# A change to a kernel

A Trainium2 kernel in Tile. Each change is traced through the code before it is run; then its result is given, and at the end why.

## The inputs

From the reference program:

~~~python
D_MODEL = 1024
BATCH = 1
SEQ = 128
DEPTH = 2
DEC_BATCH = 1
DEC_SEQ = 256
PAST_LEN = 128
GRID_W = 64
N_MIXERS = 2
N_DELTA = (DEPTH + 1) // 2
N_ATTN = DEPTH // 2
DN_DK = 128
DN_DV = 128
DN_HEADS = D_MODEL // DN_DK
DN_CONV = 3
DN_CHUNK = 64
DN_KD = DN_HEADS * DN_DK
DN_VD = DN_HEADS * DN_DV
DN_QKV = 2 * DN_KD + DN_VD
DN_PROJ = DN_QKV + DN_VD + 4 * DN_HEADS
AT_HEAD_DIM = 64
AT_HEADS = D_MODEL // AT_HEAD_DIM
AT_KV_HEADS = AT_HEADS // 4
AT_GROUPS = AT_HEADS // AT_KV_HEADS
AT_WINDOW = 128
AT_QBLK = 128
AT_PROJ = (AT_HEADS + 2 * AT_KV_HEADS) * AT_HEAD_DIM
ROPE_BASE = 10000.0
FFN_DIM = ((8 * D_MODEL // 3 + 127) // 128) * 128
FFN_CONV = 3
EPS = 1e-6
kernel_name = "hybrid_deltanet_swa_diffusion_step"
F32 = jnp.float32
_drawn_inputs = setup_inputs
def setup_inputs(seed: int = 0) -> dict:
    key = jax.random.key(seed)
    ks = jax.random.split(key, 24)
    nrm = lambda k, s, sc: jax.random.normal(k, s, F32) * sc
    D = D_MODEL
    return {
        "x_prompt": nrm(ks[0], (BATCH, SEQ, D), 1.0),
        "x_sample": nrm(ks[1], (DEC_BATCH, DEC_SEQ, D), 1.0),
        "state_delta": nrm(ks[2], (DEC_BATCH, N_DELTA, 2, DN_HEADS, DN_DK, DN_DV), 0.2),
        "cache_k": nrm(ks[3], (DEC_BATCH, N_ATTN, PAST_LEN, AT_KV_HEADS, AT_HEAD_DIM), 1.0),
        "cache_v": nrm(ks[4], (DEC_BATCH, N_ATTN, PAST_LEN, AT_KV_HEADS, AT_HEAD_DIM), 1.0),
        "c": nrm(ks[5], (DEC_BATCH, D), 1.0),
        "c_ctx": nrm(ks[6], (D,), 1.0),
        "w_ada": nrm(ks[7], (DEPTH, D, 6 * D), 0.5 * D ** -0.5),
        "b_ada": nrm(ks[8], (DEPTH, 6 * D), 0.02),
        "norm_g": 1.0 + nrm(ks[9], (DEPTH, 4, D), 0.1),
        "dn_w_in": nrm(ks[10], (N_DELTA, D, DN_PROJ), D ** -0.5),
        "dn_conv_w": nrm(ks[11], (N_DELTA, DN_CONV, DN_QKV), DN_CONV ** -0.5),
        "dn_a_log": jnp.log(jax.random.uniform(ks[12], (N_DELTA, 2, DN_HEADS), F32, 1.0, 16.0)),
        "dn_dt_bias": jax.random.uniform(ks[13], (N_DELTA, 2, DN_HEADS), F32, -4.6, -2.3),
        "dn_onorm_g": 1.0 + nrm(ks[14], (N_DELTA, DN_DV), 0.1),
        "dn_w_out": nrm(ks[15], (N_DELTA, DN_VD, D), DN_VD ** -0.5),
        "at_w_qkv": nrm(ks[16], (N_ATTN, D, AT_PROJ), D ** -0.5),
        "at_sink": nrm(ks[17], (N_ATTN, AT_HEADS), 0.5),
        "at_w_o": nrm(ks[18], (N_ATTN, AT_HEADS * AT_HEAD_DIM, D), (AT_HEADS * AT_HEAD_DIM) ** -0.5),
        "ffn_w_up": nrm(ks[19], (DEPTH, D, 2 * FFN_DIM), D ** -0.5),
        "ffn_conv_w": nrm(ks[20], (DEPTH, FFN_CONV, 2 * FFN_DIM), FFN_CONV ** -0.5),
        "ffn_conv_b": nrm(ks[21], (DEPTH, 2 * FFN_DIM), 0.02),
        "ffn_w_down": nrm(ks[22], (DEPTH, FFN_DIM, D), FFN_DIM ** -0.5),
    }
def setup_inputs(seed=0):
    import zlib
    import numpy as np
    out = dict(_drawn_inputs(seed))
    spreads = {}
    factors = {'at_sink': 8.0, 'ffn_conv_b': 5.424}
    for name, (base, spread) in spreads.items():
        noise = np.random.default_rng([zlib.crc32(name.encode()), seed]).standard_normal(out[name].shape)
        drawn = base * np.exp(spread * noise) if base else spread * noise
        out[name] = __import__('jax').numpy.asarray(drawn.astype(out[name].dtype))
    for name, factor in factors.items():
        out[name] = (out[name] * factor).astype(out[name].dtype)
    return out
~~~

## The kernel

This version passes the check below. Parts that the changes do not touch are left out, as marked.

~~~python
import math
from collections import deque
from contextlib import ExitStack
import numpy as np
import concourse.bass as bass
import concourse.bacc as bacc
import concourse.tile as tile
from concourse import mybir
from concourse.bass_utils import run_bass_kernel_spmd
F32 = mybir.dt.float32
F32R = mybir.dt.float32r
BF16 = mybir.dt.bfloat16
# ... lines 13 to 16 left out
NTOK = 384
# ... lines 18 to 31 left out
NB = 3
# ... lines 33 to 45 left out
ZD = 1
# ... lines 47 to 58 left out
class Event:
    def __init__(self):
        self.time, self.waiters = None, []
class Slots:
    def __init__(self, items=()):
        self.items = deque((i, 0.0) for i in items)
        self.waiters = []
class Task:
# ... lines 67 to 70 left out
    def prio(self):
        return self.urgency() if callable(self.urgency) else self.urgency
class Sched:
# ... lines 74 to 76 left out
        self.eng, self.start, self.cost, self.acts, self.bw, self.seq = None, 0.0, 0.0, [], 0.0, 0
        self.work = {}
    def spawn(self, gen, prio):
        t = Task(gen, prio)
        self.acts.append(lambda end: self._begin(t, end))
        return t.done
    def set(self, ev):
        self.acts.append(lambda end: self._set(ev, end))
    def put(self, slots, *items):
        for i in items:
            self.acts.append(lambda end, i=i: self._put(slots, i, end))
# ... lines 88 to 95 left out
    def dma(self, nbytes):
        self.use("Q", DQ)
        beg = max(self.start + self.cost + DL1, self.bw)
        self.bw = beg + max(DMIN, nbytes / (DBW * 1e3))
        ev = Event()
        ev.time = self.bw + DL2
        return ev
# ... lines 103 to 106 left out
        ev.time = time
# ... lines 108 to 110 left out
        ev.waiters = []
    def _put(self, slots, item, time):
        slots.items.append((item, time))
        slots.waiters.sort(key=lambda w: w[0].prio)
# ... lines 115 to 121 left out
    def _advance(self, t, val):
        granted = self.eng is not None
        while True:
# ... lines 125 to 151 left out
            if isinstance(req, Event):
                if req.time is None:
                    req.waiters.append(t)
                    return
                t.ready = max(t.ready, req.time + HOP)
            else:
                slots, n = req
                if len(slots.items) < n or any(w[0].prio <= t.prio for w in slots.waiters):
                    slots.waiters.append((t, n))
# ... lines 161 to 163 left out
    def run(self):
# ... lines 165 to 167 left out
        while True:
# ... lines 169 to 174 left out
            for t in self.pending:
                prio = t.prio
# ... lines 177 to 186 left out
class Engine:
    def __init__(self, sched, letter, eng):
        self.sched, self.letter, self.eng, self.table = sched, letter, eng, None
    def __getattr__(self, name):
        f = getattr(self.eng, name)
        def call(out, *a, lag=False, **k):
            n = math.prod(out.shape[1:])
            if self.letter == "A":
                columns = sum(w in k and not isinstance(k[w], float) for w in ("scale", "bias"))
                cost = n / 1200 + (0.155 if name == "copy" else 0.19) + 0.07 * columns + 0.19 * ("accum_out" in k)
                if name == "activation" and a[1] in TABLES and a[1] != self.table:
                    self.table, cost = a[1], cost + 1.28
            elif self.letter == "V":
                cost = n / 960 + {"scalar_tensor_tensor": 0.21, "tensor_tensor_reduce": 0.29}.get(name, 0.15)
            elif k.get("op") == ALU.pow:
                cost = 0.5 + 0.16 * n
            else:
                cost = 0.15 + n / (1000 if name == "memset" else 400)
            self.sched.use(self.letter, cost + (SAME[self.letter] if lag else 0.0))
            return f(out, *a, **k)
        return call
class Net:
    def __init__(self, ctx, tc, ins, outs):
# ... lines 210 to 212 left out
        self.s, self.mode = Sched(), (4, 4)
        self.A, self.V, self.G = (Engine(self.s, l, e) for l, e in (("A", nc.scalar), ("V", nc.vector), ("G", nc.gpsimd)))
        self.cp = ctx.enter_context(tc.tile_pool(name="const", bufs=1))
        ps = ctx.enter_context(tc.tile_pool(name="ps", bufs=1, space=bass.MemoryType.PSUM))
        self.dp = ctx.enter_context(tc.tile_pool(name="dram", bufs=1, space=bass.MemoryType.DRAM))
        banks = [ps.tile([128, 512], F32, name=f"bank{n}") for n in range(8)]
        self.pj, self.bk = Slots(banks[:3]), Slots(banks[3:])
# ... lines 220 to 222 left out
        self.x = c("x", [128, 3, D])
        self.hhi = c("hhi", [128, KD, NTOK], F32R)
        self.hlo = c("hlo", [128, KD, NTOK], F32R)
        self.raws = Slots([c(f"raw{n}", [128, 1024]) for n in range(RB)])
        self.ws = Slots([tuple(c(f"w{p}{n}", [128, 1024], F32R) for p in ("hi", "lo")) for n in range(WB)])
        self.loaded, self.wready = Slots(), Slots()
        self.junk = c("junk", [128, 512], BF16)
# ... lines 230 to 236 stand in the diff
            cost = max(0.114, n / 2400 + 0.0133) if k == 128 else n / 2400 + 0.093
        elif "tile_position" in kw:
            cost = n / 2400
        elif k == 128 and m == 128:
# ... lines 241 to 247 stand in the diff
        self.mode = mode
        self.s.use("P", cost)
    def tr(self, out, src, ident):
        self.nc.tensor.transpose(out, src, ident)
        self.pe(0.11, (4, 4))
    def dma(self, out, src):
        ev = self.s.dma(4 * math.prod(out.shape))
        self.nc.sync.dma_start(out=out, in_=src)
        return ev
    def load(self, out, src):
        yield "Q"
        ev = self.dma(out, src)
        yield ev
    def power(self, out, src, half):
        self.G.tensor_tensor(out, src, half[:, :math.prod(out.shape[1:])], op=ALU.pow)
    def t_load(self):
        while self.wsrc:
            yield from self.load_tiles(1)
    def load_tiles(self, n):
        for _ in range(n):
            raw = yield self.raws, 1
            yield "Q"
            self.s.put(self.loaded, (raw, self.dma(raw, self.wsrc.pop(0))))
    def t_split(self):
        for _ in range(self.nw):
# ... lines 273 to 277 left out
            yield from self.split(raw, *w)
# ... lines 279 to 281 left out
        if not any(item is o for o in self.once):
# ... lines 283 to 290 left out
        bank = yield (self.pj if m < 3 else self.bk), 1
# ... lines 292 to 310 left out
        self.V.tensor_tensor(lo, src, hi.bitcast(F32), op=ALU.subtract)
# ... lines 312 to 321 left out
        bank = yield self.pj, 1
# ... lines 323 to 371 left out
        csil, self.ident = c("csil", [128, 2, KD]), c("ident", [128, 128])
# ... lines 373 to 375 left out
        ev = self.dma(csil, i["c_both"])
# ... lines 377 to 379 left out
        for n, tiles in enumerate((2, 0, 2, 0, 2, 0, 0, 0)):
# ... lines 381 to 392 left out
        ev = self.dma(self.tri, i["k_tri"])
# ... lines 394 to 413 left out
        for l, n, half in self.msrc:
# ... lines 415 to 468 left out
    def mod_first(self, g):
# ... lines 470 to 472 left out
        bank = yield self.bk, 1
        for half in range(nk):
# ... lines 475 to 489 left out
        bank = yield self.bk, 1
# ... lines 491 to 495 left out
        src = bank[:, 0:4 * nk].rearrange("p (q f s) -> p q s f", q=2, s=2)
# ... lines 497 to 500 left out
        self.V.scalar_tensor_tensor(dst, dst, 1.0, gcol, op0=ALU.add, op1=ALU.mult)
# ... lines 502 to 532 left out
        ev = self.dma(self.adram[l][w].rearrange("s (f d) -> (s f) d", f=8), ab[16:32])
# ... lines 534 to 542 left out
        ev = self.dma(self.gdram[l][w].rearrange("s (f d) -> (s f) d", f=8), r)
# ... lines 544 to 551 left out
        hi, lo, one = tiles
# ... lines 553 to 589 left out
    def t_block(self, b, c):
        t, prio = self.stat[b], 1 + 0.1 * b
# ... lines 592 to 627 left out
    def t_quarter(self, b, g, c):
        s = 0 if b == 0 else 1
        yield c["shift"][1]
        bank = yield self.bk, 1
        pv = bank.rearrange("p (k t) -> p k t", k=4)
        yield "P"
        n = 8 * s + 4 * g
        one = c["shift"][0][2][:, n:n + 4].unsqueeze(2).to_broadcast([128, 4, 128])
# ... lines 636 to 649 left out
        self.V.tensor_tensor(lo, pv, hi.bitcast(F32), op=ALU.subtract)
        self.s.put(self.bk, bank)
        self.s.set(c["rg"][b][g])
    def t_first(self, b):
# ... lines 654 to 663 left out
        for g in range(2):
# ... lines 665 to 669 left out
            pv = bank.rearrange("p (k t) -> p k t", k=4)
# ... lines 671 to 713 left out
    def tm(self, act, ready, plan, l, w, tail, nxt, hook=None):
# ... lines 715 to 718 left out
        full = {k: Event() for k in uses}
# ... lines 720 to 796 left out
    def ffn(self, l, nxt):
        tc = self.tc
        with tc.tile_pool(name=f"ffn{l}", bufs=1) as pool:
# ... lines 800 to 840 left out
    def t_gates(self, bank, pool):
        i, V, A = self.i, self.V, self.A
        al, ev = self.al
# ... lines 844 to 847 left out
        bank = yield self.bk, 1
        pt = bank[:, :96].rearrange("p (b c) -> p b c", b=3)
# ... lines 850 to 863 left out
        V.tensor_scalar(x0, x, 0.0, None, op0=ALU.max)
# ... lines 865 to 868 left out
        V.tensor_scalar(z, y, 2.0, None, op0=ALU.add)
        V.reciprocal(z, z)
        V.tensor_tensor(z, z, y, op=ALU.mult)
        V.tensor_tensor(z2, z, z, op=ALU.mult)
# ... lines 873 to 875 left out
        V.scalar_tensor_tensor(q, q, 1.0, z, op0=ALU.add, op1=ALU.mult)
        V.scalar_tensor_tensor(q, q, 2.0, x0, op0=ALU.mult, op1=ALU.add)
# ... lines 878 to 884 left out
        for b in range(3):
            for d in range(2):
                self.mm(gcp[:, b, 8 * d:8 * d + 8], self.tri[:, d, :], gv[:, b, d, :], start=True, stop=True)
        self.mm(pg[:, 48:96], self.ones, g.rearrange("p b c -> p (b c)"), start=True, stop=True)
        self.gd = self.dp.tile([8, 2, NTOK], F32, name="gcdram")
# ... lines 890 to 896 left out
        V.tensor_tensor(self.ekl, tot, self.gc, op=ALU.subtract)
# ... lines 898 to 903 left out
        self.s.set(self.decays)
        for e in evs:
            yield e
        yield "Q"
        ev = self.dma(self.gd, grow)
        yield ev
        self.s.set(self.gated)
    def t_grow(self, gv, grow, d):
        bank = yield self.bk, 1
        pr = bank[:8, :NTOK].rearrange("p (b t) -> p b t", b=3)
        yield "P"
        for b in range(3):
            self.mm(pr[:, b, :], gv[:, b, d, :], self.tri[:, d, :], start=True, stop=True)
        yield "V"
        self.V.tensor_copy(grow[:, d, :], bank[:8, :NTOK])
        self.s.put(self.bk, bank)
# ... lines 920 to 956 stand in the diff
                    self.mod_goal = GOALS[0]
                if which == 0:
                    hs[h] = yield self.hslots, 1
                    hs[h]["ev"] = [Event() for _ in range(3)]
                    s.spawn(self.t_state(h, hs[h]), 5)
                bank = yield from self.fm()
                if which == 3:
                    s.spawn(self.t_z(h, bank, odone[h][0]), 4)
                else:
                    s.spawn(self.t_in(h, which, bank, hs[h]), 4)
                    if which == 2:
                        chains.append(s.spawn(self.t_chain(h, hs[h]), 1 + 0.1 * h))
            def hook():
# ... lines 970 to 972 left out
                pp = late.enter_context(tc.tile_pool(name="dn3", bufs=1))
                self.t512 = Slots([pp.tile([128, 512], F32, name=f"y{n}") for n in range(6)])
                yield "Q"
                self.load_x()
                self.lend(*[pp.tile([128, 4, 512], F32, name=f"adb{n}") for n in range(4)])
                return pp
# ... lines 979 to 1003 stand in the diff
        t["sev"] = self.dma(t["S"][:, 1, 1, :], self.i["state_delta"][1, h])
    def t_z(self, h, bank, done):
        yield self.gated
        yield "A"
        if h not in self.written:
            self.gateh.add(h)
            self.A.activation(self.oact[:, h, :], bank[:, :NTOK], AF.Silu)
            self.free_bank(bank)
            return
        self.A.activation(bank[:, :NTOK], bank[:, :NTOK], AF.Silu)
        yield "V"
        self.V.tensor_tensor(self.oact[:, h, :], self.oact[:, h, :], bank[:, :NTOK], op=ALU.mult)
        self.free_bank(bank)
        self.s.set(done)
    def t_in(self, h, which, bank, t):
# ... lines 1019 to 1021 left out
        yield from self.conv(u, bank, self.cw_dn[:, 3 * h + which, :], None)
        yield "A"
        self.A.activation(u, u, AF.Silu)
        self.s.set(t["ev"][which])
    def t_lengths(self, t, which):
        yield t["ev"][which]
        bank = yield self.bk, 1
        p = bank[:, :NTOK].rearrange("p (b t) -> p b t", b=3)
        yield "P"
        for b in range(3):
            self.tr(p[:, b, :], t["kq"][:, which, b * 128:(b + 1) * 128], self.ident)
# ... lines 1033 to 1042 left out
        bank = yield self.bk, 1
# ... lines 1044 to 1052 left out
    def t_decay(self, h, t):
        yield self.gated
        dm = t["dm"] = yield self.dms, 1
# ... lines 1056 to 1063 left out
        self.A.activation(dm, dm, AF.Exp)
    def t_chain(self, h, t):
        V, A, s = self.V, self.A, self.s
        prio = 1 + 0.1 * h
        hd = lambda a: a.rearrange("p b (d h) -> p h d b", d=2)[:, h]
        col = lambda a, d, b: a[:, b, 8 * d + h:8 * d + h + 1]
        b3 = lambda bank: bank[:, :NTOK].rearrange("p (b t) -> p b t", b=3)
        b2 = lambda bank: bank[:, :256].rearrange("p (d t) -> p d t", d=2)
        S, kt, vs, cc, rc = t["S"], t["kt"], t["vs"], t["cc"], t["rc"]
        kq = t["kq"].rearrange("p w (b t) -> p b w t", b=3)
        t["skev"] = Event()
        ld = s.spawn(self.t_decay(h, t), prio)
        lv = s.spawn(self.t_values(t), prio)
        for e in [s.spawn(self.t_lengths(t, w), prio) for w in range(2)]:
# ... lines 1078 to 1080 left out
        V.tensor_scalar(t["se"], t["ss"], EPS, None, op0=ALU.add)
        V.reciprocal(rc, t["se"])
        V.tensor_tensor(cc[:, 0], hd(self.beta), rc[:, 0:1, :].to_broadcast([128, 2, 3]), op=ALU.mult)
        V.tensor_scalar(cc[:, 1], cc[:, 0], -1.0, None, op0=ALU.mult)
        V.tensor_tensor(cc[:, 2], cc[:, 0], hd(self.ekl), op=ALU.mult)
        yield "G"
        self.power(t["sk"], t["se"][:, 0, :], self.phalf)
        self.power(t["rq"], t["se"][:, 1, :], self.mhalf)
        s.set(t["skev"])
        yield ld
        nq = yield self.nqs, 1
        N, Q, Y = nq["N"], nq["Q"], nq["Y"]
        g = yield self.bk, 2
        pgm = [g[0][:, 0:256], g[0][:, 256:512], g[1][:, 0:256]]
        yield "P"
        for b in range(3):
            self.mm(pgm[b], kq[:, b, 0, :], kq[:, b, :, :], start=True, stop=True)
        for out, w, c in ((N, 0, 1), (Q, 1, 0)):
            yield "V"
            for d in range(2):
                for b in range(3):
# ... lines 1102 to 1109 stand in the diff
        m = yield self.mains, 1
        X, Xc, R, sn = (m[n] for n in ("X", "Xc", "R", "sn"))
        def ks(step):
            bank = yield self.bk, 1
            p = b2(bank)
            yield "P"
            for d in range(2):
                b = blk[step][d]
                self.mm(p[:, d, :], kq[:, b, 0, :], S[:, b - 1, d, :], start=True, stop=True)
            yield "V"
            for d in range(2):
                b = blk[step][d]
                V.scalar_tensor_tensor(R[:, d, :], p[:, d, :], col(self.negc, d, b), vs[:, b, :], op0=ALU.mult, op1=ALU.add)
            s.put(self.bk, bank)
        yield t["sev"]
        yield from ks(1)
        bank = yield self.bk, 1
# ... lines 1127 to 1135 stand in the diff
            A.activation(Xc[:, 1, d, :], px[:, 1, d, :], AF.Copy, scale=cc[:, 2, d, blk[1][d]:blk[1][d] + 1])
        xc0 = s.spawn(self.t_context(h, t, Xc, px, sn, bank, copied), prio + 0.05)
        bank = yield self.bk, 1
        ps = b2(bank)
        yield "P"
        for d in range(2):
            self.mm(ps[:, d, :], kt[:, blk[1][d], :], Xc[:, 1, d, :], start=True, stop=True)
        yield "V"
        for d in range(2):
            V.scalar_tensor_tensor(S[:, 1 - d, d, :], S[:, d, d, :], col(self.etot, d, blk[1][d]), ps[:, d, :], op0=ALU.mult, op1=ALU.add)
        s.put(self.bk, bank)
        yield from ks(2)
        bank = yield self.bk, 1
# ... lines 1149 to 1155 stand in the diff
        yield copied
        o = yield self.norms, 1
        osb = o["osb"]
        banks = yield self.bk, 2
        po = b3(banks[0])
        pqs = banks[1].rearrange("p (b d t) -> p b d t", b=2, d=2)
        yield "P"
        for b in range(3):
            for d in range(2):
                step = 0 if b == 0 else (b if d == 0 else 3 - b)
                self.mm(po[:, b, :], Q[:, 3 * d + b, :], X[:, step, d, :], start=(d == 0), stop=(d == 1))
        for b in (1, 2):
            self.mm(pqs[:, b - 1], kq[:, b, 1, :], S[:, b - 1, :, :], start=True, stop=True)
        s.put(self.nqs, nq)
        s.spawn(self.t_main_back(xc0, m), prio)
        yield "A"
        A.copy(osb, po)
        yield "V"
        for b in (1, 2):
            for d in range(2):
                V.scalar_tensor_tensor(osb[:, b, :], pqs[:, b - 1, d, :], col(self.egc, d, b), osb[:, b, :], op0=ALU.mult, op1=ALU.add)
        s.put(self.bk, *banks)
# ... lines 1178 to 1182 left out
        V.tensor_scalar(o["rt"], o["so"], 1.0 / 128 / 128, EPS, op0=ALU.mult, op1=ALU.add)
        yield "G"
# ... lines 1185 to 1189 left out
        bank = yield self.bk, 1
        yield "P"
        for b in range(3):
            self.tr(bank[:, b * 128:(b + 1) * 128], osb[:, b, :], self.ident)
        e = yield "AV" if h not in self.gateh else "V"
        if h in self.gateh:
            if e == "A":
                yield "V"
            V.scalar_tensor_tensor(self.oact[:, h, :], bank[:, :NTOK], self.og, self.oact[:, h, :], op0=ALU.mult, op1=ALU.mult)
            s.set(self.odone[h][0])
        else:
            self.written.add(h)
            if e == "A":
                A.activation(self.oact[:, h, :], bank[:, :NTOK], AF.Copy, scale=self.og)
            else:
                V.tensor_scalar(self.oact[:, h, :], bank[:, :NTOK], self.og, None, op0=ALU.mult)
# ... lines 1206 to 1209 left out
    def t_main_back(self, ev, m):
        yield ev
        self.s.put(self.mains, m)
    def t_copy(self, out, src, bank):
        yield "V"
        self.V.tensor_copy(out, src)
    def t_context(self, h, t, Xc, px, sn, held, copied):
        yield "A"
        for d in range(2):
            self.A.activation(Xc[:, 0, d, :], px[:, 0, d, :], AF.Copy, scale=t["cc"][:, 2, d, 0:1])
        yield copied
        self.s.put(self.bk, held)
        bank = yield self.bk, 1
        yield "P"
        for d in range(2):
            self.mm(bank[:, d * 128:(d + 1) * 128], t["kt"][:, 0, :], Xc[:, 0, d, :], start=True, stop=True)
        yield "A"
        self.A.copy(sn, bank[:, :256].rearrange("p (d t) -> p d t", d=2))
        self.s.put(self.bk, bank)
# ... lines 1229 to 1241 stand in the diff
        yield "G"
        G.memset(inv, 0.0)
        G.memset(inv.rearrange("p i c -> p (i c)")[:, ::17], 1.0)
        yield ev
        yield "G"
        G.tensor_copy(X[0:24], tmp[0:24].rearrange("p j i -> p i j"))
        for r in range(15):
            if r % GR == 0:
                yield "G"
            m, c = 15 - r, r + 1
# ... lines 1252 to 1332 stand in the diff
        with tc.tile_pool(name="at", bufs=1) as pool:
            self.pool = pool
            t = lambda n, shape, dt=F32: pool.tile(shape, dt, name=n)
            self.oact = t("o", [128, KD, NTOK])
            self.amask, self.rope = t("amask", [128, 2, 384]), t("rope", [128, 2, 256])
            self.kT, self.kcT, self.kn = t("kT", [128, 2, NTOK]), t("kcT", [128, 2, 128]), t("kn", [128, 256])
            self.vt = t("vt", [128, 4, 256])
            kc, self.sink = t("kc", [128, 256]), t("sink", [128, 8, 2])
            self.xss = Slots([t(f"xs{n}", [128, NTOK]) for n in range(2)])
            self.sws = Slots([(t(f"sw{n}", [128, 256]), t(f"rc{n}", [128, 256])) for n in range(2)])
            qs = t("q", [128, 4, 512])
            self.qs = Slots([qs[:, n, :NTOK] for n in range(4)])
            ps = t("P", [128, NP * 768])
            self.Ps = Slots([dict(P=ps[:, 768 * n:768 * (n + 1)].rearrange("p (h k) -> p h k", h=2),
                                  **{k: t(f"{k}{n}", [128, 2]) for k in ("m2", "nm", "l2", "es")}) for n in range(NP)])
            self.PTs = Slots([t(f"PT{n}", [128, 384]) for n in range(4)])
            self.t512 = Slots([t(f"y{n}", [128, 512]) for n in range(6)])
            yield "Q"
# ... lines 1351 to 1355 left out
            kev, done = [Event() for _ in range(3)] + [self.inev], []
            for u in range(2):
                bank = yield from self.fm()
                kev.append(s.spawn(self.t_key(u, bank), 2))
            kev.append(s.spawn(self.t_cache(kc, e1), 3))
            yield from self.query(0, kev, done)
            ws = []
            for _ in range(2):
                w = yield self.wready, 1
                ws.append(w)
            for b in range(3):
                bank = yield self.bk, 1
                tok = slice(b * 128, (b + 1) * 128)
# ... lines 1369 to 1388 left out
        bank = yield from self.fm()
        done.append([Event() for _ in range(3)])
# ... lines 1391 to 1393 left out
        bank = yield self.bk, 1
# ... lines 1395 to 1420 left out
        bank = yield self.bk, 1
# ... lines 1422 to 1451 left out
    def t_unit(self, ti, b, q, done):
        V, A, s = self.V, self.A, self.s
# ... lines 1454 to 1456 left out
        P, m2, nm, l2, es = (w[k] for k in ("P", "m2", "nm", "l2", "es"))
# ... lines 1458 to 1474 left out
        V.tensor_tensor(es, self.sink[:, ti, :], nm, op=ALU.add)
# ... lines 1476 to 1480 left out
        V.tensor_tensor(l2, l2, es, op=ALU.add)
# ... lines 1482 to 1485 left out
        for hh in range(2):
            p = yield self.PTs, 1
            PT.append(p)
            bank = yield self.bk, 1
            yield "P"
            for kb in range(n // 128):
                c = slice(kb * 128, (kb + 1) * 128)
                self.tr(bank[:, c], P[:, hh, c], self.ident)
            if hh == 1:
                s.put(self.Ps, w)
            yield "AV"
            self.copy(p[:, :n], bank[:, :n])
            s.put(self.bk, bank)
        bank = yield self.bk, 1
# ... lines 1500 to 1502 left out
        for kb in range(nb):
            for hh in range(2):
                vc = slice((2 * u + hh) * 64, (2 * u + hh) * 64 + 64)
                self.mm(po[64 * hh:64 * hh + 64, :], self.vt[:, 0 if b == 0 else kb + 1, vc],
                        PT[hh][:, kb * 128:(kb + 1) * 128], start=(kb == 0), stop=(kb == nb - 1))
        s.put(self.PTs, *PT)
        yield "AV"
        self.copy(self.oact[:, ti, b * 128:(b + 1) * 128], po)
        s.put(self.bk, bank)
        s.set(done)
    def copy(self, out, src):
# ... lines 1514 to 1520 stand in the diff
        two = lambda a: [t for c in range(a.shape[0]) for t in pair(a[c])]
        q = two(i["at_w_q"])
        self.wsrc = [i["dn_w_ab"]] + two(i["dn_w_in"]) + two(i["dn_w_out"]) + two(i["ffn_w_up"][0]) + two(i["ffn_w_down"][0])
        self.wsrc += pair(i["at_w_k"]) + q[:1] + pair(i["at_w_v"]) + q[1:] + two(i["at_w_o"])
        self.wsrc += two(i["ffn_w_up"][1]) + two(i["ffn_w_down"][1])
        self.nw = len(self.wsrc)
        self.msrc = [(l, n, half) for l in range(2) for n in range(12) for half in range(2) if l or n > 3]
# ... lines 1528 to 1531 left out
    def main(self):
        c = self.const
        self.AB = {(l, w): Event() for l in range(2) for w in range(2) if l or w}
        self.gates = {(l, w): Event() for l in range(2) for w in range(2)}
        self.csilu, self.loadedx, self.early = Event(), Event(), Slots()
        self.abk, self.hk = [Event() for _ in range(KD)], [Event() for _ in range(KD)]
        self.adaful = Slots()
# ... lines 1539 to 1543 left out
        self.fill, self.filled = [Event() for _ in FILL], [Event() for _ in FILL]
        self.ab0 = c("ab00", [128, 2, 2, 8])
        self.ada0 = [c(f"ada{n}", [128, 4, 512]) for n in range(2)]
        self.ada = Slots()
        self.modev = Slots([c(f"modev{n}", [128, 512]) for n in range(2)])
        self.mrows = Slots([dict(m=c("mrow", [32, 4, 128]), b=c("brow", [32, 128]), g=c("grow", [32, 128]), r=c("mrow2", [32, 128]))])
        with self.tc.tile_pool(name="dn1", bufs=1) as dn1:
            yield from self.begin(dn1)
            yield from self.delta(dn1, (0, 1))
        yield from self.ffn(0, (1, 0))
        yield from self.attention((1, 1))
        yield from self.ffn(1, None)
        self.finished = True
    def begin(self, dn1):
        self.oact = dn1.tile([128, KD, NTOK], F32, name="o")
        self.tri, self.ones = dn1.tile([128, 2, 128], F32, name="tri"), dn1.tile([128, 128], F32, name="ones")
        self.decays, self.gated, self.trio, self.abread = (Event() for _ in range(4))
        with self.tc.tile_pool(name="start", bufs=1) as pool:
            t = lambda n, shape, dt=F32: pool.tile(shape, dt, name=n)
            self.slabs = Slots([t(f"first{n}", [128, 4, 512]) for n in range(3)] + self.ada0)
            self.t512 = Slots([t(f"y{n}", [128, 512]) for n in range(6)])
            self.xT, self.junk2 = t("xT", [128, KD, NTOK]), t("junk2", [128, 512])
            once = [t(f"rawf{n}", [128, 1024]) for n in range(3)], [tuple(t(f"wf{p}{n}", [128, 1024], F32R) for p in "hl") for n in range(2)]
# ... lines 1567 to 1569 left out
            self.xev = Event()
# ... lines 1571 to 1576 left out
            for m in range(NFIRST):
                self.firsts.append(Event())
# ... lines 1579 to 1583 left out
            bank = yield from self.fm()
# ... lines 1585 to 1587 left out
def _constants():
    p = np.arange(128)
    k = {}
    k["k_ident"] = np.eye(128, dtype=np.float32)
    fwd = p[:, None] <= p[None, :]
    bwd = p[:, None] >= p[None, :]
    k["k_tri"] = np.stack([fwd, bwd], 1).astype(np.float32)
    k["k_maskt"] = np.where(np.stack([fwd, bwd], 1), np.float32(0), np.float32(NEG)).astype(np.float32)
# ... lines 1596 to 1602 stand in the diff
    k["k_amask"] = am
    inv = np.power(np.float32(10000.0), -np.arange(0, 32, 2, dtype=np.float32) / np.float32(32)).astype(np.float32)
    pos = np.arange(256)
    row, col = (pos // 64).astype(np.float32), (pos % 64).astype(np.float32)
    d = p % 64
    ang = np.where(d[:, None] < 32, row[None, :], col[None, :]).astype(np.float32) * inv[d % 16][:, None]
    sgn = np.where((d % 32) < 16, -1.0, 1.0).astype(np.float32)
    k["k_rope"] = np.stack([np.cos(ang), np.sin(ang) * sgn[:, None]], 1).astype(np.float32)
    k["k_sel"] = np.stack([(p % 32 == s) for s in range(2)], 1).astype(np.float32)
    return k
def _fm(w):
    n = w.shape[1] // 128
    return w.reshape(8, 128, n, 128).transpose(2, 1, 0, 3)
def _pair(t):
    n = t.shape[0]
    return t.reshape(n // 2, 2, 128, 1024).transpose(0, 2, 1, 3).reshape(n // 2, 128, 2048)
def _tm(w):
    return w.reshape(-1, 2, 128, 1024).transpose(0, 2, 1, 3).reshape(-1, 128, 2048)
def layouts(a):
# ... lines 1622 to 1625 left out
    i["cache_k"] = a["cache_k"][0, 0].reshape(128, 256)
    i["cache_v"] = a["cache_v"][0, 0].reshape(128, 256)
    i["c_both"] = np.stack([a["c_ctx"].reshape(8, 128).T, a["c"][0].reshape(8, 128).T], 1)
    i["cols0"] = np.stack([v.reshape(8, 128).T for v in (a["b_ada"][0, :1024], a["b_ada"][0, 1024:2048], a["norm_g"][0, 0])], 1)
    i["w_ada"] = a["w_ada"].reshape(2, 2, 4, 128, 12, 512).transpose(0, 4, 1, 3, 2, 5)
    w = a["w_ada"][0][:, :2048].reshape(8, 128, 2, 8, 128)
    slabs = []
    for g0, g1 in GROUPS:
        t = w[:, :, :, g0:g1].reshape(8, 128, 256 * (g1 - g0)).transpose(1, 0, 2)
        slabs += np.split(t, g1 - g0, axis=1)
    i["w_ada0"] = np.stack([t.reshape(128, 4, 512) for t in slabs])
# ... lines 1637 to 1640 left out
    i["dn_w_in"] = _pair(np.stack([t[8 * (1, 0, 2, 3)[w_] + h] for h, w_ in DN_TILES]))
    ab = np.zeros((1024, 128), w.dtype)
# ... lines 1643 to 1683 left out
~~~

## The check

Each version is built for the chip and then run in the instruction-level simulator with its race detector on. The run must end, and the outputs must be finite and agree with the reference within bounds. A version can fail by a data race, a semaphore race, a deadlock, NaN or inf, wrong values, a read of memory that it has not written, or a refusal by the build. The simulator fills memory that was never written with NaN and refuses most reads of bytes that still belong to an earlier tile. Tile gives a tile its slot at its first write; tiles of one tag take their slots in the order in which the code first writes them, while other ready work may be reordered; a deadlock over slots is found when the kernel is built. The race detector takes semaphore waits and drains, with what follows from them, as order. Queue order serves between TensorE's matmuls and transposes, except in the row-tile case below; on another engine it does not order a compute instruction's write after an earlier compute instruction's read, whatever the distance. It also counts as data races, when nothing orders them, two engines on one PSUM bank and 32-partition quadrant, reads included; two matmuls from different row tiles of one tiling mode into one bank and quadrant; and two Pool instructions in which different Q7 cores both read or both write the same 16 partitions, the cores being counted from each operand's start partition. A wait on an engine's compute instruction covers its earlier compute instructions. Most reads of SBUF or PSUM bytes last written under another tensor's name are refused, padding included.

## Change 1, to the kernel above

~~~diff
--- before.py
+++ after.py
@@ -230,7 +230,7 @@
         self.stat = [[c(f"stat{b}{q}", [128, 5]) for q in range(2)] for b in range(3)]
     def const(self, name, shape, dtype=F32):
         return self.cp.tile(shape, dtype, name=name)
-    def mm(self, out, lhsT, rhs, **kw):
+    def mm(self, out, lhsT, rhs, share=1, **kw):
         self.nc.tensor.matmul(out, lhsT, rhs, **kw)
         n, k, m = math.prod(rhs.shape[1:]), lhsT.shape[0], math.prod(lhsT.shape[1:])
         if rhs.dtype == F32R:
@@ -241,7 +241,7 @@
             cost = 2 * max(0.112, 2 * n / 2400 + 0.003)
         else:
             cost = max(0.05, 4 * n / 2400 * (0.5 if k <= 64 or m <= 64 else 1.0))
-        self.pe(cost, (-(-k // 32), -(-m // 32)))
+        self.pe(cost / share, (-(-k // 32), -(-m // 32)))
     def pe(self, cost, mode):
         if mode != self.mode:
             cost += 0.3 if 1 in (mode[1], self.mode[1]) else 0.1
@@ -920,37 +920,41 @@
     def dn_diag_view(self, flat, d):
         v = flat.rearrange("(q r) -> q r", r=2064)[24 * d:24 * d + 24, :2048]
         return v.rearrange("q (j i) -> q j i", i=128)[:, :, 0:16]
-    def scratch(self, n):
-        return self.x.rearrange("p b d -> p (b d)")[:, n * 768:(n + 1) * 768].rearrange("p (a b) -> p a b", a=6)
+    def scratch(self, at, a, b):
+        return self.x.rearrange("p b d -> p (b d)")[:, at:at + a * b].rearrange("p (a b) -> p a b", a=a)
+    def workspace(self, n):
+        w = self.scratch(1056 * n, 12, 32)
+        return dict(w=w, Z=w[:, 0:6], W=w[:, 6:12], V1=self.scratch(1056 * n + 384, 6, 32), V2=self.scratch(1056 * n + 576, 3, 32),
+                    T=self.scratch(1056 * n + 672, 3, 64), V3=self.scratch(1056 * n + 864, 3, 64))
     def delta(self, pool, nxt):
         tc, i, s = self.tc, self.i, self.s
         with ExitStack() as late:
             inner = ExitStack()
             hp = inner.enter_context(tc.tile_pool(name="dn2", bufs=1))
             t = lambda n, shape, dt=F32: hp.tile(shape, dt, name=n)
-            self.maskt, self.mask16 = (t(n, [128, 2, 128]) for n in ("maskt", "mask16"))
+            self.maskt, self.mask16 = t("maskt", [128, 2, 128]), t("mask16", [128, 6, 32])
             self.og = t("og", [128, 1])
             self.vfs = Slots([t(f"vf{n}", [128, NTOK]) for n in range(NVF)])
-            self.dms = Slots([t(f"dm{n}", [128, 2, NTOK]) for n in range(2)] + [self.scratch(2).rearrange("p (d b) t -> p d (b t)", d=2)])
+            self.dms = Slots([t(f"dm{n}", [128, 2, NTOK]) for n in range(2)])
             heads = [dict(S=t(f"S{n}", [128, 2, 2, 128]), kq=t(f"kq{n}", [128, 2, NTOK]), kt=t(f"kt{n}", [128, 3, 128]),
                           vs=t(f"vs{n}", [128, 3, 128]), ss=t(f"ss{n}", [128, 2, 3]), se=t(f"se{n}", [128, 2, 3]),
                           rc=t(f"rc{n}", [128, 2, 3]), sk=t(f"sk{n}", [128, 3]), rq=t(f"rq{n}", [128, 3]),
                           cc=t(f"cc{n}", [128, 3, 2, 3])) for n in range(KB)]
             self.hslots = Slots(heads)
             nqs = [dict(N=t(f"N{n}", [128, 6, 128]), Q=t(f"Q{n}", [128, 6, 128]), Y=t(f"Y{n}", [128, 6, 128]),
-                        zeroed=Event(), **{k: self.dp.tile([99072], F32, name=f"{k}{n}") for k in ("nd", "td", "yd")})
+                        zeroed=Event(), nd=self.dp.tile([99072], F32, name=f"nd{n}"), zd=self.dp.tile([24576], F32, name=f"zd{n}"))
                    for n in range(NB)]
             self.nqs = Slots(nqs)
-            self.sol = Slots([{n: t(n, [48, 16, 16]) for n in ("X", "inv", "invt", "tmp")}])
-            self.Ts = Slots([self.scratch(0), self.scratch(1)])
-            self.mains = Slots()
-            mains = dict(X=self.scratch(3).rearrange("p (s d) t -> p s d t", s=3), Xc=t("Xc", [128, 2, 2, 128]),
-                         R=t("R", [128, 2, 128]), sn=t("sn", [128, 2, 128]))
+            self.sol = Slots([{n: t(n, [48, 16, 16]) for n in ("X", "inv", "tmp")}])
+            works = [self.workspace(n) for n in range(2)]
+            self.works = Slots(works)
+            self.mains = Slots([dict(X=self.scratch(2304, 6, 128).rearrange("p (s d) t -> p s d t", s=3), Xc=t("Xc", [128, 2, 2, 128]),
+                                     R=t("R", [128, 2, 128]), sn=t("sn", [128, 2, 128]))])
             self.norms = Slots([dict(osb=t(f"osb{n}", [128, 3, 128]), **{k: t(f"{k}{n}", [128, 3]) for k in ("so", "rt", "rs")})
                                 for n in range(2)])
             self.odone = odone = [[Event()] for _ in range(H)]
             self.gateh, self.written = set(), set()
-            s.spawn(self.t_zero(nqs, mains), 8)
+            s.spawn(self.t_zero(nqs, works), 8)
             hs, chains = {}, []
             for h, which in DN_TILES:
                 if which == 3 and h >= EARLYZ:
@@ -979,25 +983,23 @@
             self.ahs, self.recycle = Slots(self.hslices()), 0
             plan = [[(2 * j, hf), (2 * j + 1, hf)] for hf in (1, 0) for j in range(4)]
             yield from self.tm(self.oact, odone, plan, 0, 0, min(TAIL, 3), nxt, hook)
-    def t_zero(self, nqs, mains):
+    def t_zero(self, nqs, works):
         i = self.i
         yield "Q"
         self.dma(self.og, i["dn_onorm_g"])
         self.dma(self.maskt, i["k_maskt"])
         self.dma(self.mask16, i["k_mask16"])
-        zero = self.x[:, 2, 637:]
+        for nq in nqs:
+            yield "G"
+            self.G.memset(nq["Y"], 0.0)
+            yield "Q"
+            ev = self.dma(nq["zd"].rearrange("(p r) -> p r", p=128), nq["Y"].rearrange("p a b -> p (a b)")[:, :192])
+            yield ev
+            self.s.set(nq["zeroed"])
         yield "G"
-        self.G.memset(zero, 0.0)
-        for n in range(NB):
-            yield "Q"
-            for k in ("td", "yd"):
-                for half in range(2):
-                    ev = self.dma(nqs[n][k].rearrange("(a p r) -> a p r", a=2, r=387)[half], zero)
-            yield ev
-            self.s.set(nqs[n]["zeroed"])
-            if n == 0 and ZD:
-                yield self.gated
-        self.s.put(self.mains, mains)
+        for w in works:
+            self.G.memset(w["T"][0:32, :, 32:64], 0.0)
+            self.G.memset(w["T"][96:128, :, 0:32], 0.0)
     def t_state(self, h, t):
         yield "Q"
         self.dma(t["S"][:, 0, 0, :], self.i["state_delta"][0, h])
@@ -1102,8 +1104,9 @@
                     V.scalar_tensor_tensor(out[:, 3 * d + b, :], pgm[b][:, w * 128:(w + 1) * 128], cc[:, c, d, b:b + 1],
                                            t["dm"][:, d, b * 128:(b + 1) * 128], op0=ALU.mult, op1=ALU.mult)
             if w == 0:
-                inv = s.spawn(self.t_inverse(h, N, Y, nq, t), prio)
+                inv = s.spawn(self.t_inverse(h, N, Y, nq), prio)
         s.put(self.bk, *g)
+        s.put(self.dms, t["dm"])
         yield lv
         yield inv
         blk = ((0, 0), (1, 2), (2, 1))
@@ -1127,9 +1130,9 @@
         px = bank.rearrange("p (s d t) -> p s d t", s=2, d=2)
         yield "P"
         for d in range(2):
-            self.mm(px[:, 1, d, :], Y[:, 3 * d + blk[1][d], :], R[:, d, :], start=True, stop=True)
+            self.mm(px[:, 1, d, :], Y[:, 3 - 3 * d + blk[1][d], :], R[:, d, :], start=True, stop=True)
         for d in range(2):
-            self.mm(px[:, 0, d, :], Y[:, 3 * d, :], vs[:, 0, :], start=True, stop=True)
+            self.mm(px[:, 0, d, :], Y[:, 3 - 3 * d, :], vs[:, 0, :], start=True, stop=True)
         copied = s.spawn(self.t_copy(X[:, 0:2], px, bank), prio)
         yield "A"
         for d in range(2):
@@ -1149,7 +1152,7 @@
         px2 = b2(bank)
         yield "P"
         for d in range(2):
-            self.mm(px2[:, d, :], Y[:, 3 * d + blk[2][d], :], R[:, d, :], start=True, stop=True)
+            self.mm(px2[:, d, :], Y[:, 3 - 3 * d + blk[2][d], :], R[:, d, :], start=True, stop=True)
         yield "A"
         A.copy(X[:, 2], px2)
         s.put(self.bk, bank)
@@ -1229,13 +1232,13 @@
         yield "Q"
         ev = self.dma(self.o["state_delta_new"][:, h].rearrange("d k v -> k d v"), sn)
         yield ev
-    def t_inverse(self, h, N, Y, nq, t):
-        s, G = self.s, self.G
-        nd, td, yd = nq["nd"], nq["td"], nq["yd"]
+    def t_inverse(self, h, N, Y, nq):
+        s, G, V, A = self.s, self.G, self.V, self.A
+        nd, zd = nq["nd"], nq["zd"]
         full = lambda a: a.rearrange("(p r) -> p r", p=6)[:, :16384].rearrange("p (j i) -> j p i", i=128)
         yield from self.load(full(nd), N)
         w = yield self.sol, 1
-        X, inv, invt, tmp = (w[n] for n in ("X", "inv", "invt", "tmp"))
+        X, inv, tmp = (w[n] for n in ("X", "inv", "tmp"))
         yield "Q"
         self.dma(tmp[0:24], self.dn_diag_view(nd, 0))
         ev = self.dma(X[24:48], self.dn_diag_view(nd, 1))
@@ -1252,81 +1255,106 @@
             a, below = tmp[:, :m, :c], inv[:, c:, :c]
             G.tensor_tensor(a, X[:, c:, r:r + 1].to_broadcast([48, m, c]), inv[:, r:r + 1, :c].to_broadcast([48, m, c]), op=ALU.mult)
             G.tensor_tensor(below, below, a, op=ALU.add, lag=True)
-        G.tensor_copy(invt, inv.rearrange("p i c -> p c i"))
         yield nq["zeroed"]
         yield "Q"
-        for d in range(2):
-            a, y = (inv, invt) if d == 0 else (invt, inv)
-            sl = slice(24 * d, 24 * d + 24)
-            self.dma(self.dn_diag_view(td, d), a[sl])
-            ev = self.dma(self.dn_diag_view(yd, d), y[sl])
+        blocks = zd.rearrange("(q r c) -> q r c", r=32, c=32)
+        for e in range(2):
+            c = slice(16 * e, 16 * e + 16)
+            ev = self.dma(blocks[:, c, c], inv[e::2])
         yield ev
         s.put(self.sol, w)
-        T = yield self.Ts, 1
-        yield "Q"
-        self.dma(T, full(td))
-        ev = self.dma(Y, full(yd))
-        yield ev
-        Vs = t["dm"].rearrange("p d (b t) -> p (d b) t", b=3)
+        w = yield self.works, 1
+        Z, W, V1, V2, T, V3 = (w[n] for n in ("Z", "W", "V1", "V2", "T", "V3"))
+        yield from self.load(Z, zd.rearrange("(p r c) -> r p c", r=128, c=32))
+        flat = lambda a: a.rearrange("p a b -> p (a b)")
+        q4 = [slice(32 * m, 32 * m + 32) for m in range(4)]
+        Ts = lambda d, r, p: (Z[r, p, :] if d == 0 else W[r, 3 + p, :])
+        Ys = lambda d, r, p: (W[r, p, :] if d == 0 else Z[r, 3 + p, :])
+        yd = lambda d: slice(3 - 3 * d, 6 - 3 * d)
         prio = 1 + 0.1 * h
-        for e in [s.spawn(self.t_low(d, N, T, Y, Vs), prio) for d in range(2)]:
-            yield e
-        for n in (32, 64):
-            jobs = []
-            for d in range(2):
-                for g in range(64 // n):
-                    a, b = (2 * g, 2 * g + 1) if d == 0 else (2 * g + 1, 2 * g)
-                    jobs.append((n, d, slice(a * n, (a + 1) * n), slice(b * n, (b + 1) * n)))
-            for e in [s.spawn(self.t_high(*j, N, T, Y, Vs), prio) for j in jobs]:
-                yield e
-        s.put(self.Ts, T)
-        s.put(self.dms, t["dm"])
-    def t_low(self, d, N, T, Y, Vs):
-        b3 = lambda bank: bank[:, :NTOK].rearrange("p (a b) -> p a b", a=3)
-        q = slice(3 * d, 3 * d + 3)
-        bank = yield self.bk, 1
-        pv = b3(bank)
+        yield "V"
+        V.transpose(flat(W), flat(Z))
+        bank = yield self.bk, 1
+        pv = bank[:, :192].rearrange("p (a b) -> p a b", a=6)
+        yield "P"
+        for n in range(6):
+            for a in q4:
+                self.mm(pv[a, n, :], N[a, n, a], Ts(n // 3, a, n % 3), share=4, start=True, stop=True)
+        yield "V"
+        V.tensor_tensor(V1, pv, self.mask16, op=ALU.mult)
+        s.put(self.bk, bank)
+        bank = yield self.bk, 1
+        pz = bank[:, :192].rearrange("p (a b) -> p a b", a=6)
+        yield "P"
+        for n in range(6):
+            for a in q4:
+                l, r = (W, V1) if n < 3 else (V1, Z)
+                self.mm(pz[a, n, :], l[a, n, :], r[a, n, :], share=4, start=True, stop=True)
+        yield "V"
+        V.tensor_tensor(Z, Z, pz, op=ALU.add)
+        V.transpose(flat(W), flat(Z))
+        s.put(self.bk, bank)
+        placed = s.spawn(self.t_place(w, Y), prio)
+        jobs = ((0, q4[0], q4[1]), (1, q4[3], q4[2]), (0, q4[2], q4[3]), (1, q4[1], q4[0]))
+        bank = yield self.bk, 1
+        pv = bank[:, :96].rearrange("p (a b) -> p a b", a=3)
         yield "P"
         for p in range(3):
-            self.mm(pv[:, p, :], N[:, 3 * d + p, :], T[:, 3 * d + p, :], start=True, stop=True)
-        yield "V"
-        self.V.tensor_tensor(Vs[:, q, :], pv, self.mask16[:, d:d + 1, :].to_broadcast([128, 3, 128]), op=ALU.mult)
-        self.s.put(self.bk, bank)
-        bank = yield self.bk, 1
-        py = b3(bank)
+            for d, a, b in jobs:
+                self.mm(pv[b, p, :], N[a, 3 * d + p, b], Ts(d, a, p), share=4, start=True, stop=True)
+        yield "A"
+        A.copy(V2, pv)
+        s.put(self.bk, bank)
+        banks = yield self.bk, 2
+        pt, py = (bank[:, :96].rearrange("p (a b) -> p a b", a=3) for bank in banks)
         yield "P"
         for p in range(3):
-            self.mm(py[:, p, :], Vs[:, 3 * d + p, :], Y[:, 3 * d + p, :], start=True, stop=True)
-        yield "V"
-        self.V.tensor_tensor(Y[:, q, :], Y[:, q, :], py, op=ALU.add)
-        yield "P"
+            for d, a, b in jobs[:2]:
+                self.mm(pt[b, p, :], Ys(d, b, p), V2[b, p, :], share=2, start=True, stop=True)
         for p in range(3):
-            self.tr(py[:, p, :], Y[:, 3 * d + p, :], self.ident)
-        yield "V"
-        self.V.tensor_copy(T[:, q, :], py)
-        self.s.put(self.bk, bank)
-    def t_high(self, n, d, a, b, N, T, Y, Vs):
-        q = slice(3 * d, 3 * d + 3)
-        b3 = lambda bank: bank[:, :NTOK].rearrange("p (a b) -> p a b", a=3)
-        bank = yield self.bk, 1
-        pv = b3(bank)
-        yield "P"
-        for p in range(3 * d, 3 * d + 3):
-            self.mm(pv[b, p - 3 * d, a], N[a, p, b], T[a, p, a], start=True, stop=True)
-        yield "A"
-        self.A.copy(Vs[b, q, a], pv[b, :, a])
-        self.s.put(self.bk, bank)
-        bank = yield self.bk, 1
-        py = b3(bank)
-        yield "P"
-        for p in range(3 * d, 3 * d + 3):
-            if n == 32:
-                self.mm(py[b, p - 3 * d, a], Y[b, p, b], Vs[b, p, a], start=True, stop=True)
-            self.mm(py[a, p - 3 * d, b], Vs[b, p, a], Y[b, p, b], start=True, stop=True)
-        yield "V"
-        if n == 32:
-            self.V.tensor_copy(T[b, q, a], py[b, :, a])
-        self.V.tensor_copy(Y[a, q, b], py[a, :, b])
+            for d, a, b in jobs:
+                self.mm(py[a, p, :], V2[b, p, :], Ys(d, b, p), share=4, start=True, stop=True)
+        yield "V"
+        V.tensor_copy(T[q4[1], :, 0:32], pt[q4[1]])
+        V.tensor_copy(T[q4[2], :, 32:64], pt[q4[2]])
+        s.put(self.bk, banks[0])
+        out = s.spawn(self.t_off(jobs, Y, yd, py, banks[1]), prio)
+        yield placed
+        jobs = tuple((d, slice(64 * d, 64 * d + 64), slice(64 - 64 * d, 128 - 64 * d)) for d in range(2))
+        bank = yield self.bk, 1
+        pv = bank[:, :192].rearrange("p (a b) -> p a b", a=3)
+        yield "P"
+        for p in range(3):
+            for d, a, b in jobs:
+                self.mm(pv[b, p, :], N[a, 3 * d + p, b], T[a, p, :], share=2, start=True, stop=True)
+        yield "A"
+        A.copy(V3, pv)
+        s.put(self.bk, bank)
+        yield out
+        bank = yield self.bk, 1
+        py = bank[:, :192].rearrange("p (a b) -> p a b", a=3)
+        yield "P"
+        for p in range(3):
+            for d, a, b in jobs:
+                self.mm(py[a, p, :], V3[b, p, :], Y[b, 3 - 3 * d + p, b], share=2, start=True, stop=True)
+        for d, a, b in jobs:
+            yield "AV"
+            self.copy(Y[a, yd(d), b], py[a])
+        s.put(self.bk, bank)
+        s.put(self.works, w)
+    def t_place(self, w, Y):
+        for m in range(4):
+            r = slice(32 * m, 32 * m + 32)
+            yield "AG"
+            self.copy(w["T"][r, :, 32 * (m % 2):32 * (m % 2) + 32], w["Z"][r, 0:3] if m < 2 else w["W"][r, 3:6])
+        for m in range(4):
+            r = slice(32 * m, 32 * m + 32)
+            yield "AG"
+            self.copy(Y[r, :, r], w["w"][r, 3:9])
+    def t_off(self, jobs, Y, yd, py, bank):
+        for d, a, b in jobs:
+            yield "AV"
+            self.copy(Y[a, yd(d), b], py[a])
         self.s.put(self.bk, bank)
     def attention(self, nxt):
         tc, i, s = self.tc, self.i, self.s
@@ -1514,7 +1542,7 @@
         if self.s.eng == "A":
             self.A.copy(out, src)
         else:
-            self.V.tensor_copy(out, src)
+            {"V": self.V, "G": self.G}[self.s.eng].tensor_copy(out, src)
     def run(self):
         i = self.i
         pair = lambda a: [a[:, :1024], a[:, 1024:]]
@@ -1596,7 +1624,9 @@
     half = (p // 16) % 2
     same = (p[:, None] // 32) == (p[None, :] // 32)
     mf = same & (half[:, None] == 0) & (half[None, :] == 1)
-    k["k_mask16"] = np.stack([mf.T, mf], 1).astype(np.float32)
+    m16 = np.stack([mf.T, mf], 1).reshape(4, 32, 2, 4, 32)
+    m16 = np.concatenate([m16[m, :, :, m] for m in range(4)])
+    k["k_mask16"] = np.repeat(m16, 3, axis=1).astype(np.float32)
     am = np.zeros((128, 2, 384), np.float32)
     am[:, 0, 128:256] = np.where(p[None, :] <= p[:, None], 0, NEG)
     am[:, 1, 0:128] = np.where(p[None, :] >= p[:, None], 0, NEG)
~~~

### Trace

1. Hunks in order.
- `mm`: new `share` argument, divides the cost estimate only.
- `scratch`/`workspace`: two workspaces inside `self.x` at 1056n. `mask16` becomes [128,6,32], `dms` drops to 2 slots, DRAM `zd` (24576) replaces `td`/`yd`, `works` replaces `Ts`, `mains` is filled at once with X at column 2304.
- `t_zero`: memset of Y, DMA of zeros to `zd`, memsets of two T corners. `yield self.gated` goes.
- `t_chain`: `dm` returned earlier; Y index becomes `3 - 3*d + blk`.
- `t_inverse`: one DMA pair `inv[e::2]` into `zd`, DVE transposes, 32×32 and 64×64 tiled matmuls on `self.bk` banks, `t_place`, `t_off`.
- `copy`: gains a GpSimd arm.
- `_constants`: `k_mask16` becomes [128,6,32].

2. Layout in `self.x` (3072 columns). Workspace n takes 384+192+96+192+192 = 1056 columns: 0..1056 and 1056..2112. X takes 2304..3072. No overlap. `zd` = 128×192 = 6×128×32 = 24×32×32 = 24576, consistent in all three views.

3. `inv[e::2]` as DMA source. Dim 0 steps two partitions, starting at e, 24 rows. The Trainium skill (DMA: Bandwidth & Descriptors) rules out partition steps in non-leading dims only; on a stepped leading dim the Trainium skill does not say, so a refusal stays possible but is not shown. Index check: inv partition 2q+e = 8n+2m+e gives q = 4n+m, which is Z rows 32m.., matrix n, sub-block e. Correct. Off-diagonal 16×16 parts of `zd` come from the zero DMA, behind `yield nq["zeroed"]`.

4. Who writes each new buffer first? Z: load from `zd`. W: `V.transpose(flat(W), flat(Z))`, 32×32 blocks, each matrix exactly 32 columns wide. V1: `tensor_tensor` of `pv` (all 4×6 tiles written) with `mask16`. V2: `jobs` has b = q1, q2, q3, q0, so all 128 partitions of `pv[:, :96]` are written before `A.copy(V2, pv)`. T: `t_place` writes rows 0-31 cols 0:32, rows 32-63 cols 32:64, rows 64-95 cols 0:32, rows 96-127 cols 32:64; the V copies write rows 32-63 cols 0:32 and rows 64-95 cols 32:64; `t_zero` covers the last two corners. Y: memset whole, then diagonal and off blocks. No unwritten read appears.

5. The removed `yield self.gated`. The T memsets land in `self.x` columns 672.. and 1728..; the old zero region sat in x block 2. Whether x is still read then is decided in lines left out (`begin`, `load_x`). `t_zero` is spawned in `delta`, after `begin` returns.

6. Mask and algebra. d=0: `inv` is lower, Ts = Z; V1 = (N_blockᵀ·Z) masked to rows half 1, cols half 0 (`mf.T`); `pz` = Wᵀ·V1 = Z·V1, added to Z. d=1: Ts = W, `pz` = V1ᵀ·Z, mask `mf`; Z holds the transposed side. `np.repeat(m16, 3, axis=1)` gives d0,d0,d0,d1,d1,d1, matching n = 0..5. `w[r, 3:9]` = Z[3:6] then W[0:3], so Y[0:3] holds d=1 and Y[3:6] holds d=0, matching `3 - 3*d`. The indexing holds.

7. First tiled group: `mm(pv[a, n, :], N[a, n, a], Ts(...))`. Operands start at partition 32m, output at partition 32m: tile (32m, 32m). Trip n=0: rows 0,1,2,3 write quadrants 0,1,2,3 of one bank; n=5 the same. Each quadrant is written by one row tile only. But the bank comes from `self.bk` and other tiled matmuls used it earlier; between them lies a V or A read that waits on PE and the next PE write waits on that read, which gives order. `pz` has the same diagonal pattern, closed likewise.

8. Second group, level 32: `pv[b, p, :]` with row tile a. Jobs: row0→quad1, row3→quad2, row2→quad3, row1→quad0. For p = 0, 1, 2 the map repeats, so each quadrant again sees a single row tile. `pt[b]` with `jobs[:2]`: row1→quad1, row2→quad2 in banks[0]. `py[a]` with row b: row1→quad0, row2→quad3, row3→quad2, row0→quad1 in banks[1]. One row tile per bank and quadrant; the separate bank for `pt` keeps row2→quad2 apart from row3→quad2. Level 64: rows 0-63→partitions 64-127, rows 64-127→0-63, for `pv` and for `py`. No row-tile conflict. All have `start=True, stop=True`, so the clearing of written-bits loses nothing.

9. PSUM readers. `t_off` copies `py[a]` on A or V, each a different quadrant of one bank tile; the last loop splits by 64 partitions. `pt` is read by V only. No two engines on one quadrant. GpSimd in `t_place` reads `w["Z"]`, `w["W"]`, `w["w"]` and writes T, Y: all SBUF, legal.

10. DVE two-input rule: `V.tensor_tensor(V1, pv, mask16)` and `(Z, Z, pz)` have one PSUM input and start at partition 0. `V.transpose` after the add reads Z on the same engine and rewrites W after PE read it; Tile's tracked dependences put waits there.

11. Pool core rule for the new GpSimd work, cores counted from each operand's start partition. `t_place` on G with r = 32..63: cores 0,1 handle partitions 32-47, 48-63, where a full-range Pool instruction uses cores 2,3. Writes: `G.memset(nq["Y"], 0.0)` writes partitions 32-47 by core 2; a G copy to `Y[r, :, r]` writes them by core 0, but these are the same tile bytes, ordered by a dependence and long chains. Harder case: m=1 copy reads Z partitions 32-47 by core 0, beside solver instructions of another head, `G.tensor_tensor(a, X[:, c:, ...], inv[...])` on 48 partitions, which read partitions 32-47 by core 2. Different tensors, so data flow gives no wait between them. Also `G.memset(w["T"][96:128, ...])` writes partitions 96-111 by core 0, where `G.memset(nq["Y"])` wrote them by core 2×3 = core 6. Between those lie the Y→`zd` DMA and the memset on T[0:32]; neither makes Pool wait for its own earlier memset, unless the wait for x's earlier readers covers it. The Trainium skill (GPSIMD Engine Reference) states that consecutive Pool instructions are no barrier between cores. Every printed Pool instruction of the old code starts at partition 0; these are the first with an offset start. The check counts such a pair as a data race. Whether the builder inserts waits for this pair is not shown.

12. Removed waits. `s.put(self.dms, ...)` moves up; `dm` is no longer used as `Vs`, its last reads are the Q loop just above. `dms` with 2 slots and `works` with 2 are returned on every path; `yield out` and `yield placed` come from spawned tasks needing no further slot. No cycle.

13. Weighing. Values, coverage, space and row-tile banking close in steps 2-10. Two doubts stay: a refusal of `inv[e::2]` at build (first in time, but unsupported by a stated rule), and the Pool core pairs of step 11, where `T[96:128]` memset against the last Y memset occurs on every schedule and the `"AG"` copies against the solver add more pairs, with no printed line ordering them. The data race is the expected first failure.

Verdict before the run: it fails with a data race (chance of passing: 40 in 100).

### Result

The version passed the check. It also gave the right result on a Trainium2 chip.

## Why change 1 passed

A near version failed with a data race:

~~~text
PsumBankConflict: PSUM bank conflict (core 0): PE WRITE(bank5_68) and the earlier PE WRITE(bank5_68) both use PSUM bank 5, partitions 64-95, and nothing orders them: the earlier instruction is PE instruction #573 and engine PE is only synchronized with PE instructions through #565. PSUM collision: two Tensor Engine matmuls from different row tiles (stationary operands at SBUF partitions 64 and 96, tiling mode 32x32) write the same PSUM bank quadrant (partitions 64-95 and 64-95) without ordering. The PE array runs different row tiles of one tiling mode concurrently; on trn2 this is NRT error 1004 (PSUM_COLLISION) at 4 or more fp32 columns per matmul and silently wrong sums at 1-2 columns.
[cut]
~~~

From that version to this one:

~~~diff
--- before.py
+++ after.py
@@ -1306,6 +1306,6 @@
         A.copy(V2, pv)
         s.put(self.bk, bank)
-        bank = yield self.bk, 1
-        pt, py = (bank[:, 96 * n:96 * n + 96].rearrange("p (a b) -> p a b", a=3) for n in range(2))
+        banks = yield self.bk, 2
+        pt, py = (bank[:, :96].rearrange("p (a b) -> p a b", a=3) for bank in banks)
         yield "P"
         for p in range(3):
@@ -1318,5 +1318,6 @@
         V.tensor_copy(T[q4[1], :, 0:32], pt[q4[1]])
         V.tensor_copy(T[q4[2], :, 32:64], pt[q4[2]])
-        out = s.spawn(self.t_off(jobs, Y, yd, py, bank), prio)
+        s.put(self.bk, banks[0])
+        out = s.spawn(self.t_off(jobs, Y, yd, py, banks[1]), prio)
         yield placed
         jobs = tuple((d, slice(64 * d, 64 * d + 64), slice(64 - 64 * d, 128 - 64 * d)) for d in range(2))
~~~

The weakest place is the 32×32 group in `t_inverse` that writes `pt` and `py` under one `yield "P"`. The deciding rule comes from the check and the message: two matmuls from different row tiles of one tiling mode may not write one bank and quadrant unordered, and queue order does not count. The Trainium skill (PSUM — Partial Sum Buffer) agrees, including error 1004 at 4 or more columns. These matmuls write 32.

With `jobs[:2]`, `pt[b, p, :]` goes from stationary partition 32 to output 32-63, and from 64 to 64-95. `py[a, p, :]` goes 32→0-31, 64→96-127, 96→64-95 and 0→32-63.

The near version cut both views from one bank, `bank[:, 96 * n:96 * n + 96]`. Partitions 64-95 were then written from stationary partitions 64 and 96, as in the message for bank 5. The pair is likely the `pt` matmul of `(1, q4[3], q4[2])` and the `py` matmul of `(0, q4[2], q4[3])`. Disjoint columns did not help. Partitions 32-63 had a like pair (32 and 0), which the printed message does not report.

The same matmuls stand here. `banks = yield self.bk, 2` protects them: each quadrant of each bank sees one row tile. `s.put(self.bk, banks[0])` follows the `pt` copies, and `t_off` returns `banks[1]`.

The trace in hindsight. Step 8 closed the real risk but named only the quadrant 2 pair; quadrant 1 needed the split too.

Steps 11 and 13 went wrong. Step 11 admits "Whether the builder inserts waits for this pair is not shown", yet step 13 says the pair "occurs on every schedule" and forecasts a race. It assumed that no printed wait means no wait, though the printed code holds no semaphore wait at all; Tile emits them.

The cited skill page warns of a read after another core's write. Whether an `"AG"` copy lands on GpSimd is decided in lines left out.

The memsets and `inv[e::2]` stand in the passing version, with no race or refusal reported. What orders the memsets is not printed.

To carry over. When a change issues 32×32 tiled matmuls back to back, list stationary start partition, bank and output quadrant for each one, and check that no bank and quadrant is written from two row tiles, even at disjoint columns. In Tile code the absence of a printed wait does not show a race.
